# A change to a kernel

A Trainium2 kernel in Tile. Each change is traced through the code before it is run; then its result is given, and at the end why.

## The inputs

From the reference program:

~~~python
D_MODEL = 1024
BATCH = 1
SEQ = 512
DEPTH = 2
GRID_W = 64
CTX_LEN = 256
N_MOD = 6
NORM_EPS = 1e-6
MLA_HEADS = 8
MLA_Q_RANK = 384
MLA_KV_RANK = 256
MLA_NOPE = 64
MLA_ROPE = 32
MLA_V = 64
ROPE_THETA = 10000.0
Q_BLOCK = 128
GDN_HEADS = 4
GDN_DK = 64
GDN_DV = 64
GDN_CONV = 3
GDN_CHUNK = 64
GLA_HEADS = 4
GLA_DK = 32
GLA_DV = 64
GLA_GATE_RANK = 16
GLA_NORMALIZER = 16.0
GLA_CHUNK = 16
FFN_HIDDEN = 2560
FFN_CONV = 3
D_MIX = MLA_HEADS * MLA_V + GDN_HEADS * GDN_DV + GLA_HEADS * GLA_DV
GDN_QKV = GDN_HEADS * (2 * GDN_DK + GDN_DV)
IN_SIZES = (MLA_Q_RANK, MLA_KV_RANK, MLA_ROPE,
            GDN_QKV, GDN_HEADS * GDN_DV, 2 * GDN_HEADS, 2 * GDN_HEADS,
            GLA_HEADS * GLA_DK, GLA_HEADS * GLA_DK, GLA_HEADS * GLA_DV, GLA_HEADS * GLA_DV,
            2 * GLA_GATE_RANK)
IN_SPLITS = tuple(int(s) for s in np.cumsum(IN_SIZES)[:-1])
D_IN_PROJ = sum(IN_SIZES)
kernel_name = 'hybrid_mla_gdn_gla_dit_block'
F32 = jnp.float32
~~~

The reference program's inputs, by name, type and shape:

~~~text
x: float32 [1, 512, 1024]
c: float32 [1, 1024]
ctx: float32 [1, 256, 1024]
c_ctx: float32 [1024]
w_ada: float32 [2, 1024, 6144]
b_ada: float32 [2, 6144]
norm_mix_pre: float32 [2, 1024]
norm_mix_post: float32 [2, 1024]
norm_ffn_pre: float32 [2, 1024]
norm_ffn_post: float32 [2, 1024]
w_in: float32 [2, 1024, 2512]
mla_q_norm: float32 [2, 384]
mla_w_uq: float32 [2, 384, 768]
mla_kv_norm: float32 [2, 256]
mla_w_ukv: float32 [2, 256, 1024]
gdn_conv_w: float32 [2, 3, 768]
gdn_a_log: float32 [2, 2, 4]
gdn_dt_bias: float32 [2, 2, 4]
gdn_norm: float32 [2, 64]
gla_w_gk: float32 [2, 2, 16, 128]
gla_b_gk: float32 [2, 2, 128]
gla_norm: float32 [2, 64]
w_out: float32 [2, 1024, 1024]
ffn_w_in: float32 [2, 1024, 5120]
ffn_b_in: float32 [2, 5120]
ffn_conv_w: float32 [2, 3, 5120]
ffn_conv_b: float32 [2, 5120]
ffn_w_out: float32 [2, 2560, 1024]
~~~

## The kernel

This version passes the check below. Parts that the changes do not touch are left out, as marked.

~~~python
import math
from contextlib import ExitStack
import numpy as np
import concourse.bacc as bacc
import concourse.bass as bass
import concourse.tile as tile
from concourse import mybir
from concourse.bass_utils import run_bass_kernel_spmd
F32 = mybir.dt.float32
F32R = mybir.dt.float32r
U32 = mybir.dt.uint32
AF = mybir.ActivationFunctionType
ALU = mybir.AluOpType
AX = mybir.AxisListType.X
PSUM = bass.MemoryType.PSUM
D = 1024
KT = 8
T = 768
TC = 256
DEPTH = 2
EPS = 1e-6
TCK = dict(schedule_with_timeline_sim=True)
QR, KVR = 384, 256
FH = 2560
NJ = FH // 128
KW = 772
XS, CS = (256, 768), (0, 256)
P_BA, P_G1, P_G2, P_QN, P_KVN, P_CW, P_BGK, P_FBI, P_FCW, P_FCB, P_HN, P_N = \
    0, 48, 56, 64, 67, 69, 87, 89, 129, 249, 289, 291
P_PO, P_N = P_N, P_N + 16
PA = (0, 1, 3, 4, 6, 7)
WP = ((1, 1),)
SQB = 3
PD = 3
XT = (2, 0, 1, 0, 1, 0, 1, 0)
LM = 1
MOB = 1
HB = 14
NS = 2
R3, B3 = 0, 0
NF = 3
_C = {}
_cn = 0
for _n, _w in (("ident", 128), ("sel2", 2), ("bd64", 128), ("triF", 128), ("triR", 128), ("I64", 64), ("mL", 128),
               ("mA", 128), ("I32", 32), ("qm", 4), ("cmF", 4), ("cmR", 4), ("mb", 2), ("pc", 2),
               ("selkr", 128), ("glam", 448), ("hm", 4)):
    _C[_n] = (_cn, _cn + _w)
    _cn += _w
C_N = _cn
def constants():
    c = np.zeros((128, C_N), np.float32)
    def put(n, a):
        c[:, _C[n][0]:_C[n][1]] = np.asarray(a, np.float32).reshape(128, -1)
# ... lines 54 to 56 left out
    same = (p[:, None] // 64) == (p[None, :] // 64)
# ... lines 58 to 99 left out
class Net:
    def __init__(self, nc, tc, a, out, dbg=None, layers=DEPTH):
        self.nc, self.tc, self.a, self.out, self.dbg = nc, tc, a, out, dbg or {}
        self.uid, self.turn, self.ph = 0, {}, 0
        self.tags = "abcd"
        self.layers = layers
        with ExitStack() as es:
            self.es = es
            self.main()
    def nm(self, s):
        self.uid += 1
        return f"{s}_{self.uid}"
    def dump(self, name, ap):
        if name in self.dbg:
            self.nc.sync.dma_start(self.dbg[name], ap)
    def c(self, n):
        lo, hi = _C[n]
        return self.cst[:, lo:hi]
    def fm(self, col, n=1):
        return self.fmt[:, col:col + n]
    def dram(self, shape, tag, bufs=2):
        return self.dr.tile(shape, F32, name=self.nm(tag), tag=tag, bufs=bufs)
    def kt(self, dt=F32, name="k"):
        return self.F1.tile([128, KW], dt, name=self.nm(name), tag="k", bufs=4)
    def keep(self, tag):
        return self.F.tile([128, 512], F32, name=self.nm(tag), tag=tag, bufs=6)
    def ws(self, tag, n=512):
        return self.G.tile([128, n], F32, name=self.nm(tag), tag=tag, bufs=NF)
    def h2(self):
        return self.B.tile([128, 512], F32, name=self.nm("h"), tag="h", bufs=HB)
    def s1(self, pool=None):
        return (pool or self.B).tile([128, 256], F32, name=self.nm("s"), tag="s", bufs=4 if pool is None else 6)
    def bb(self):
        return self.ps.tile([128, 1024], F32, name=self.nm("bb"), tag="bb", bufs=2)
    def ab(self, tags=None):
        tags = tags or self.tags
        self.turn[tags] = n = self.turn.get(tags, -1) + 1
        t = tags[n % len(tags)]
        return self.ps.tile([128, 512], F32, name=self.nm(t), tag=t, bufs=1)
    def split(self, src, hi, lo, eng=None):
        self.nc.scalar.copy(hi, src)
        (eng or self.nc.vector).tensor_tensor(lo, src, hi.bitcast(F32), op=ALU.subtract)
    def raw(self):
        return self.W.tile([128, 1024], F32, name=self.nm("wr"), tag="wr", bufs=3)
    def wsplit(self, src, n=1024):
        raw = self.raw()
        self.nc.sync.dma_start(raw[:, :n], src)
        his, los = [], []
        for o in range(0, n, 512):
            w = min(512, n - o)
            hi = self.W.tile([128, 512], F32R, name=self.nm("wh"), tag="wh", bufs=3)
            lo = self.W.tile([128, 512], F32R, name=self.nm("wl"), tag="wl", bufs=3)
            self.split(raw[:, o:o + w], hi[:, :w], lo[:, :w], self.nc.gpsimd if (o // 512, self.ph) in WP else None)
            his.append(hi)
            los.append(lo)
        return his, los
    def mm(self, out, l, r, start, stop):
        self.nc.tensor.matmul(out, l, r, start=start, stop=stop)
    def transpose(self, out, src):
        self.nc.tensor.transpose(out, src, self.c("ident"))
    def fprod(self, ps, wh, wl, xh, xl, segs, nk, order=None):
        for a, b in segs:
            o = ps[:, 256 + a:256 + b]
            for n, k in enumerate(order or range(nk)):
                sl = slice((k % 4) * 128, (k % 4 + 1) * 128)
                w1, w0 = wh[k // 4][:, sl], wl[k // 4][:, sl]
                self.mm(o, w0, xh[k][:, a:b], n == 0, False)
                self.mm(o, w1, xl[k][:, a:b], False, False)
                self.mm(o, w1, xh[k][:, a:b], False, n == nk - 1)
    def rsqrt(self, out, ss, scale, bias):
        self.nc.scalar.activation(out, ss, AF.Sqrt, bias=bias, scale=scale)
        self.nc.vector.reciprocal(out, out)
    def small(self, n, tag, bufs=1, dt=F32):
        return self.S.tile([128, n], dt, name=self.nm(tag), tag=tag, bufs=bufs)
    def pool(self, name, side="left"):
        p = self.tc.tile_pool(name=name, bufs=1, side=side)
        return p, p.__enter__()
    @staticmethod
    def close(p):
        p.__exit__(None, None, None)
    def main(self):
        nc, tc, a = self.nc, self.tc, self.a
        ent = self.es.enter_context
        self.S = ent(tc.tile_pool(name="S", bufs=1))
        self.W = ent(tc.tile_pool(name="W", bufs=1))
        self.ps = ent(tc.tile_pool(name="ps", bufs=1, space=PSUM))
        self.dr = ent(tc.tile_pool(name="dr", bufs=1, space=bass.MemoryType.DRAM))
        S = self.S
        ct = S.tile([128, 256], F32, name="ct")
        nc.sync.dma_start(ct, a["cT"])
        self.cT = S.tile([128, 256], F32, name="cTs")
        nc.scalar.activation(self.cT, ct, AF.Silu)
        self.cst = S.tile([128, C_N], F32, name="cst")
        self.ones = S.tile([128, 128], F32, name="ones")
        nc.vector.memset(self.ones, 1.0)
        self.eps = S.tile([128, 2], F32, name="eps")
        nc.vector.memset(self.eps[:, 0:1], EPS)
# ... lines 197 to 203 left out
        Np, N = self.pool("N")
        self.bg = [self.ada(0, (0, 1), lambda: N.tile([128, 1024], F32, name=self.nm("aw"), tag="aw", bufs=8))]
        self.xt = []
        for k in range(KT):
            self.tick(XT[k])
            x = X.tile([128, T], F32, name=self.nm("x"), tag=f"x{k}")
            nc.sync.dma_start(x, a["xT"][k])
            self.xt.append(x)
        self.load_params(0)
        rbs = [self.rms(N, self.xt, *s) for s in (XS, CS)]
        self.tick(99)
        nc.sync.dma_start(self.cst[:, head:], a["cst"][:, head:])
        later = [self.ada(0, (2, 3, 4, 5))]
        for s, rb in zip((XS, CS), rbs):
# ... lines 218 to 222 left out
    def open_H(self):
        self.Hp, H = self.pool("H")
        self.hh = [H.tile([128, T], F32R, name=self.nm("hh"), tag=f"hh{k}") for k in range(KT)]
        self.hl = [H.tile([128, T], F32R, name=self.nm("hl"), tag=f"hl{k}") for k in range(KT)]
    def layer(self, l, later):
        nc, tc, a = self.nc, self.tc, self.a
        self.l = l
        self.last = last = l == DEPTH - 1
        self.osegs = [XS] if last else [XS, CS]
        self.otiles = [2, 3, 4, 5] if last else [2, 3, 4, 5, 0, 1]
        three = [(256, 512), (512, 768)] + ([] if last else [CS])
        self.rounds = three if last or B3 else [XS, CS]
# ... lines 235 to 241 left out
        self.krope = self.dram([128, T], "krope")
# ... lines 243 to 249 left out
        Ap, self.A = self.pool("A")
# ... lines 251 to 257 left out
        mh, ml = ([M.tile([128, T], F32R, name=self.nm(z), tag=f"{z}{i}") for i in range(KT)] for z in ("mh", "ml"))
        def mixed(i):
            f = ml[i][:, o:].bitcast(F32)
            nc.sync.dma_start(f, self.mix[i][:, o:])
            self.split(f, mh[i][:, o:], ml[i][:, o:])
        self.xt = []
        for k in range(KT):
            x = X.tile([128, T], F32, name=self.nm("x"), tag=f"x{k}")
# ... lines 266 to 272 left out
        for p in (A2p, Ap):
            self.close(p)
        for i in range(KT):
            self.dump(f"mix{i}_{l}", self.mix[i][:, o:])
        self.ph = 1
        self.tags = "abcd"
        self.open_H()
        Np, Y = self.pool("N")
        Yp, yl = self.pool("y")
        y = [yl.tile([128, T], F32, name=self.nm("y"), tag=f"y{m}") for m in range(KT)]
# ... lines 283 to 290 left out
        for k in range(KT):
            self.dump(f"xa{k}_{l}", self.xt[k][:, o:])
        self.close(Mp)
        self.ph = 2
        if not last:
            self.bg.append(self.ada(l + 1, range(6)))
        Up, U = self.pool("U", "right")
        if not last:
            self.xres = [self.dram([128, T], f"xres{k}", 1) for k in range(KT)]
        g = self.gate(1)
# ... lines 301 to 323 left out
    def load_params(self, l):
        nc, a = self.nc, self.a
        self.fmt = self.S.tile([128, P_N], F32, name=self.nm("fmt"), tag="fmt", bufs=2)
        nc.sync.dma_start(self.fmt, a["fm"][l])
        self.row = self.S.tile([128, 16], F32, name=self.nm("row"), tag="row", bufs=2)
        nc.sync.dma_start(self.row, a["rowp"][l].partition_broadcast(128))
        self.wgk = self.S.tile([32, 256], F32, name=self.nm("wgk"), tag="wgk", bufs=1)
        nc.sync.dma_start(self.wgk, a["wgk"][l])
    def coefs(self, s, r):
        nc, m = self.nc, self.modTs[self.l]
        sc, sh = self.small(8, f"msc{r}", 2), self.small(8, f"msh{r}", 2)
        b = self.fm(P_BA + 24 * s, 16)
        nc.vector.tensor_tensor(sh, m[:, 3 * s, :, r], b[:, 0:8], op=ALU.add)
        nc.vector.tensor_tensor(sc, m[:, 3 * s + 1, :, r], b[:, 8:16], op=ALU.add)
        nc.vector.scalar_tensor_tensor(sc, sc, 1.0, self.fm(P_G2 if s else P_G1, 8), op0=ALU.add, op1=ALU.mult)
        return sc, sh
    def gate(self, s):
        nc, m = self.nc, self.modTs[self.l]
        out = []
        for r in range(2):
            g = self.small(8, f"mg{r}", 2)
            nc.vector.tensor_tensor(g, m[:, 3 * s + 2, :, r], self.fm(P_BA + 24 * s + 16, 8), op=ALU.add)
            nc.vector.tensor_tensor(g, g, self.fm(P_PO + 8 * s, 8), op=ALU.mult)
            out.append(g)
        return out
    def tick(self, n):
        for _ in range(n):
            if self.bg:
                try:
                    next(self.bg[0])
                except StopIteration:
                    self.bg.pop(0)
    def ada(self, l, mods, raw=None):
        nc = self.nc
        if l not in self.modTs:
            self.modTs[l] = self.S.tile([128, 6, 8, 2], F32, name=self.nm("modT"), tag="modT", bufs=2)
        for m in mods:
            for h in range(4):
                c0 = m * 1024 + h * 256
                raws = []
                for k in range(2):
                    rt = (raw or self.raw)()
                    src = self.a["w_ada"][l, k * 512:(k + 1) * 512, c0:c0 + 256].rearrange("(k p) c -> p k c", p=128)
                    nc.sync.dma_start(rt.rearrange("p (k c) -> p k c", k=4), src)
                    raws.append(rt)
                pss = self.ab()
                for k in range(8):
                    q = 32 * (k % 4)
                    self.mm(pss[q:q + 32, :256], self.cT[:, k * 32:(k + 1) * 32], raws[k // 4][:, (k % 4) * 256:(k % 4 + 1) * 256], k < 4, k >= 4)
                part = self.W.tile([128, 256], F32, name=self.nm("part"), tag="part", bufs=2)
                nc.scalar.copy(part, pss[:, :256])
                for k in range(2):
                    self.mm(pss[:, 256 + 2 * k:258 + 2 * k], part[:, k * 128:(k + 1) * 128], self.c("sel2"), True, True)
                nc.vector.tensor_copy(self.modTs[l][:, m, 2 * h:2 * h + 2], pss[:, 256:260].rearrange("p (k r) -> p k r", r=2))
                yield
    def rms(self, N, src, a, b):
        nc, n = self.nc, b - a
        nt = n // 128
        def tile(tag, bufs):
            return N.tile([128, 512], F32, name=self.nm(tag), tag=tag, bufs=bufs)[:, :n]
        acc = [tile("acc", 4) for _ in range(2)]
        for k in range(KT):
            sq = acc[k] if k < 2 else tile("sq", SQB)
            nc.scalar.activation(sq, src[k][:, a:b], AF.Square)
            if k >= 2:
                (nc.vector, nc.gpsimd)[k % 2].tensor_tensor(acc[k % 2], acc[k % 2], sq, op=ALU.add)
        ps = self.ab()
        for t in range(nt):
            for i in range(2):
                self.mm(ps[:, t:t + 1], acc[i][:, t * 128:(t + 1) * 128], self.ones[:, 0:1], i == 0, i == 1)
        r = self.small(4, "rms", 4)[:, :nt]
        self.rsqrt(r, ps[:, :nt], 1.0 / D, self.eps[:, 0:1])
        dk = tile("sq", SQB)
        b3 = [128, nt, 128]
        nc.vector.tensor_tensor(dk.rearrange("p (t j) -> p t j", j=128), self.c("ident").unsqueeze(1).to_broadcast(b3),
                                r.unsqueeze(2).to_broadcast(b3), op=ALU.mult)
        ps = self.ab()
        self.mm(ps[:, :n], self.ones, dk, True, True)
        rb = tile("rb", 2)
        nc.scalar.copy(rb, ps[:, :n])
        return rb
    def post(self, N, s, seg, y, g=None):
        nc, (a, b) = self.nc, seg
        g = (g or self.gate(s))[1 if a < 256 else 0]
        rb = self.rms(N, y, a, b)
        for k in range(KT):
            yk, xk = y[k][:, a:b], self.xt[k][:, a:b]
            nc.vector.scalar_tensor_tensor(yk, yk, g[:, k:k + 1], rb, op0=ALU.mult, op1=ALU.mult)
            (nc.vector, nc.gpsimd)[k % 2].tensor_tensor(xk, xk, yk, op=ALU.add)
    def prenorm(self, N, s, seg, rb=None):
        nc, (a, b) = self.nc, seg
        sc, sh = self.coefs(s, 1 if a < 256 else 0)
        rb = self.rms(N, self.xt, a, b) if rb is None else rb
        for k in range(KT):
            v = N.tile([128, 512], F32, name=self.nm("v"), tag="sq", bufs=SQB)[:, :b - a]
# ... lines 419 to 428 left out
    def project_in(self, later):
        nc, l, last = self.nc, self.l, self.last
        w = self.a["w_in"][l]
        XC = [XS, CS]
        o = 256 if last else 0
        def fmt(i, segs=XC):
            wh, wl = self.wsplit(w[i])
            ps = self.bb()
            self.fprod(ps, wh, wl, self.hh, self.hl, segs, KT)
            self.tick(1)
            return ps
        def gate(x):
            for i in range(2):
                ps = fmt(14 + 2 * x + i, self.osegs)
                m = self.kt(name="zg")
                nc.scalar.activation(m[:, o:T], ps[:, 256 + o:], AF.Silu)
                nc.gpsimd.tensor_scalar(m[:, o:T], m[:, o:T], self.fm(P_HN + x), 1.0, op0=ALU.mult, op1=ALU.mult)
                nc.sync.dma_start(self.zd[x][:, i, o:], m[:, o:T])
        def tok(pool, tag):
            return pool.tile([128, 6, 256], F32, name=self.nm(tag), tag=tag)
# ... lines 449 to 467 left out
        def gdn(m):
            dst = dsts[m]
            for i in range(2):
# ... lines 471 to 473 left out
                for a, b in segs:
# ... lines 475 to 481 left out
                    if m != 1:
                        sq = self.F1.tile([128, 512], F32, name=self.nm("sq"), tag="sq", bufs=2)
# ... lines 484 to 504 left out
        for dst, i, segs, oo in ((self.gkd, 7, XC, 0), (self.gqd, 8, self.osegs, o)):
# ... lines 506 to 523 left out
        self.cq, self.ckv = [], []
        self.rr = self.small(12, "rr", 2)
        for lst, n, base, pcol, segs, oo in ((self.ckv, 2, 9, P_KVN, XC, 0), (self.cq, 3, 11, P_QN, self.osegs, o)):
# ... lines 527 to 547 left out
        ab = self.small(96, "abt")
# ... lines 549 to 555 left out
        ab = ab.rearrange("p (t e) -> p t e", e=16)
        av, bv = ab[:, :, 0:8], ab[:, :, 8:16]
        sh = [128, 6, 8]
        def sm(tag):
            return self.small(48, tag).rearrange("p (t e) -> p t e", e=8)
# ... lines 561 to 564 left out
        nc.scalar.activation(e, e, AF.Ln, bias=1.0)
        nc.vector.scalar_tensor_tensor(g, z, 0.0, e, op0=ALU.max, op1=ALU.add)
        na = self.small(8, "na")
# ... lines 568 to 570 left out
        nc.scalar.activation(be, bv, AF.Exp, scale=-1.0)
        nc.vector.tensor_scalar(be, be, 1.0, None, op0=ALU.add)
        nc.vector.reciprocal(be, be)
        ps = self.ab()
# ... lines 575 to 587 left out
        for src, dst in ((eg, self.egs), (ek, self.eks)):
# ... lines 589 to 597 left out
        ps = self.ab()
# ... lines 599 to 605 left out
    def rstep(c):
        return 3 - c if c < 4 else 15 - c
    def conv_silu(self, ps, col, segs):
        nc = self.nc
        u, y = self.kt(name="u"), self.kt(name="cy")
        self.padded(u, ps, segs)
        lo = 258 if len(segs) == 1 else 0
# ... lines 613 to 616 left out
        nc.vector.scalar_tensor_tensor(yv, u[:, lo:lo + n], w[0], yv, op0=ALU.mult, op1=ALU.add)
        nc.vector.scalar_tensor_tensor(yv, u[:, lo + 2:lo + 2 + n], w[2], yv, op0=ALU.mult, op1=ALU.add)
        nc.scalar.activation(yv, yv, AF.Silu)
        return y
    def padded(self, u, ps, segs, bias=None):
        nc = self.nc
        if CS in segs:
            nc.gpsimd.memset(u[:, 0:1], 0.0)
        nc.gpsimd.memset(u[:, 257:259], 0.0)
        if XS in segs:
            nc.gpsimd.memset(u[:, 771:772], 0.0)
        for a, b in segs:
            o = 1 if a == 0 else 3
            if bias is None:
                nc.scalar.copy(u[:, a + o:b + o], ps[:, 256 + a:256 + b])
            else:
                nc.scalar.activation(u[:, a + o:b + o], ps[:, 256 + a:256 + b], AF.Identity, bias=bias)
    def gdn_prep(self, qtok, ssv):
        nc, last = self.nc, self.last
        o = 2 if last else 0
        nc.scalar.activation(ssv[:, 0], ssv[:, 0], AF.Sqrt, bias=self.eps[:, 0:1])
        nc.scalar.activation(ssv[:, 1, o:], ssv[:, 1, o:], AF.Sqrt, bias=self.eps[:, 1:2], scale=64.0)
        nc.vector.reciprocal(ssv[:, 0], ssv[:, 0])
        nc.vector.reciprocal(ssv[:, 1, o:], ssv[:, 1, o:])
        self.KQ, self.AT, self.TT = [None] * 6, [None] * 6, [None] * 6
        for n, t in enumerate((0, 1, 2, 5, 3, 4)):
            nx = 1 if (last and t < 2) else 2
            self.gt = "bcd"[n % NF]
            ps = self.ab(self.gt)
            for x in range(nx):
                z = (self.ktok, qtok)[x][:, t]
                zv = z.rearrange("p (h d) -> p h d", d=64)
                nc.gpsimd.tensor_tensor(zv, zv, ssv[:, x, t].unsqueeze(2).to_broadcast([128, 4, 64]), op=ALU.mult)
                for i in range(2):
                    self.transpose(ps[:, (2 * i + x) * 128:(2 * i + x + 1) * 128], z[:, i * 128:(i + 1) * 128])
            kq = self.keep("kq")
            self.KQ[t] = kq.rearrange("p (i x c) -> p i x c", i=2, x=2)
            nc.scalar.copy(self.KQ[t][:, :, :nx], ps.rearrange("p (i x c) -> p i x c", i=2, x=2)[:, :, :nx])
            self.gdn_tile(t)
    def bd(self, out, src, mask, eng=None):
        n = src.shape[1]
        s = src.unsqueeze(2).to_broadcast([128, n, 4, 32])
        m = mask.unsqueeze(1).unsqueeze(3).to_broadcast([128, n, 4, 32])
        (eng or self.nc.vector).tensor_tensor(out.rearrange("p (e q j) -> p e q j", e=n, q=4), s, m, op=ALU.mult)
    def gdn_tile(self, t):
# ... lines 662 to 665 left out
        KQ = self.KQ[t]
        gct = self.gc[:, t].unsqueeze(2).to_broadcast([128, 8, 64])
        E = self.ws("e")
        Ev = E.rearrange(v8, e=8)
        nc.gpsimd.tensor_tensor(Ev, self.c("I64").unsqueeze(1).to_broadcast([128, 8, 64]), gct, op=ALU.mult)
        ps = self.ab(self.gt)
        self.mm(ps, self.c("bd64"), E, True, True)
        nc.vector.tensor_tensor(Ev, ps.rearrange(v8, e=8), gct, op=ALU.subtract)
# ... lines 674 to 676 left out
        L = self.ws("l")
# ... lines 678 to 683 left out
        if need_o:
            A = self.AT[t] = self.keep("at")
# ... lines 686 to 694 left out
            def hv(z):
                return z.rearrange("p (d x y j) -> p d x y j", d=2, x=2, y=2)[:, :, :, h2]
# ... lines 697 to 703 left out
        Q = self.ws("s", 256)
# ... lines 705 to 707 left out
        def products(out, lhs, rhs):
            for e in range(8):
                for q in range(4):
                    r = slice(32 * q, 32 * q + 32)
                    self.mm(out(r, e), lhs[r, e], rhs(r, e), True, True)
# ... lines 713 to 727 left out
        ps = self.ab(self.gt)
        yv = ps[:, :256].rearrange(v8, e=8)
        xv = ps[:, 256:].rearrange(v8, e=8)
        Y = self.ws("y", 256)
# ... lines 732 to 739 left out
        TT = self.TT[t] = self.keep("tt")
# ... lines 741 to 758 left out
    def gdn_scan(self):
        nc, l, last = self.nc, self.l, self.last
        Sb = self.C.tile([128, 2, 2, 128], F32, name=self.nm("Sb"), tag="Sb")
# ... lines 762 to 765 left out
        def s1():
            return self.s1(self.C)
        for n in range(12):
# ... lines 769 to 806 left out
            if need_o:
# ... lines 808 to 819 left out
                if m > n:
                    ost[n] = self.C.tile([128, 256], F32, name=self.nm("ost"), tag="ost", bufs=4)
# ... lines 822 to 833 left out
    def gates(self, i, pieces):
        zt = (self.B if i else self.C).tile([128, 2, 256], F32, name=self.nm("zt"), tag="zt", bufs=2)
        o = 0
        for a, b in pieces:
            self.nc.sync.dma_start(zt[:, :, o:o + b - a], self.zd[i][:, :, a:b])
            o += b - a
        return zt
    def ungates(self, zt, i, pieces):
        o = 0
        for a, b in pieces:
            self.nc.sync.dma_start(self.md[i][:, :, a:b], zt[:, :, o:o + b - a])
            o += b - a
# ... lines 846 to 852 left out
        nc.gpsimd.tensor_tensor(ov, ov, ss.unsqueeze(2).to_broadcast([128, 4, 64]), op=ALU.mult)
        ps = self.ab("cd" if i else "bc")
# ... lines 855 to 860 left out
    def gla(self):
        nc, last = self.nc, self.last
        SC = -1.0 / 16
        c64 = "p (c j) -> p c j"
        ident, hm, hp = self.c("ident"), self.c("hm"), self.c("mb")
        St = self.B.tile([128, 2, T], F32, name=self.nm("St"), tag="St")
        self.gv = self.B.tile([128, 6, 256], F32, name=self.nm("gv"), tag="gv")
# ... lines 868 to 872 left out
        for a, b in (CS, XS):
            n, nt = b - a, (b - a) // 128
            nch, ch0, t0 = n // 64, a // 64, a // 128
            def seg():
                return self.h2()[:, :n]
            def load(d):
                z = seg()
                nc.sync.dma_start(z[:d.shape[0]], d[:, a:b])
                return z
# ... lines 882 to 906 left out
            def totb(d):
                return tot[:, d * 12 + ch0:d * 12 + ch0 + nch].unsqueeze(2).to_broadcast(t3)
            for d in range(2):
# ... lines 910 to 921 left out
                U = self.h2()
# ... lines 923 to 950 left out
            def two():
                t = self.B.tile([128, 1024], F32, name=self.nm("q2"), tag="q2", bufs=3)
                return t[:, :2 * n].rearrange("p (y c) -> p y c", y=2)
# ... lines 954 to 956 left out
            A = self.B.tile([128, 1024], F32, name=self.nm("A"), tag="A")
            nc.gpsimd.memset(A, 0.0)
            for li, w in enumerate((32, 16, 8, 4, 2, 1, 0)):
                x = self.B.tile([128, 1024], F32, name=self.nm("x"), tag="x", bufs=2)
# ... lines 961 to 1019 left out
    def mla_project(self, A1):
        nc, l, last = self.nc, self.l, self.last
        XC = [XS, CS]
        o = 256 if last else 0
        ident = self.c("ident")
        def at(tag, bufs, dt=F32, n=T):
            return A1.tile([128, n], dt, name=self.nm(tag), tag=tag, bufs=bufs)
        def load(lst, tag, o):
            hi, lo = [], []
            for d in lst:
                f = self.raw()
                nc.sync.dma_start(f[:, o:T], d[:, o:])
                h_, l_ = at(tag + "h", len(lst), F32R), at(tag + "l", len(lst), F32R)
                self.split(f[:, o:T], h_[:, o:], l_[:, o:])
                hi.append(h_)
                lo.append(l_)
            return hi, lo
        kvh, kvl = load(self.ckv, "kv", 0)
        cqh, cql = load(self.cq, "cq", o)
        rk, rq = self.rr[:, 0:6], self.rr[:, 6:12]
        self.srq = self.small(6, "srq", 2)
        t0 = o // 128
        nc.vector.tensor_scalar(self.srq[:, t0:], rq[:, t0:], 96.0 ** -0.5, None, op0=ALU.mult)
        rkb = at("tab", 1)
        ps = self.bb()
        for t in range(6):
            dk = at("dk", 2, n=128)
            nc.gpsimd.tensor_scalar(dk, ident, rk[:, t:t + 1], 1.0, op0=ALU.mult, op1=ALU.mult)
            self.mm(ps[:, 256 + t * 128:384 + t * 128], self.ones, dk, True, True)
        nc.scalar.copy(rkb, ps[:, 256:])
        self.V = []
        wh, wl = self.wsplit(self.a["w_uv"][l])
        for t in range(6):
            ps = self.ab()
            ts = slice(t * 128, (t + 1) * 128)
            for k in range(2):
                self.mm(ps, kvl[k][:, ts], wh[k], k == 0, False)
                self.mm(ps, kvh[k][:, ts], wl[k], False, False)
                self.mm(ps, kvh[k][:, ts], wh[k], False, k == 1)
            v = self.A.tile([128, 512], F32, name=self.nm("V"), tag=f"V{t}")
            nc.scalar.mul(v, ps, rk[:, t:t + 1])
            self.V.append(v)
        self.Kd, self.Qd = [], []
        for p in range(4):
            wh, wl = self.wsplit(self.a["w_uk"][l, p], 256)
            ps = self.bb()
            self.fprod(ps, wh, wl, kvh, kvl, XC, 2)
# ... lines 1067 to 1071 left out
        for e in range(2):
            rope = at("tab", 1)
            nc.sync.dma_start(rope, self.a["rope"][e])
            for p in range(4):
# ... lines 1076 to 1080 left out
                d = self.dram([128, T], f"Qd{p}{e}")
                nc.sync.dma_start(d[:, o:], f[:, o:])
                self.Qd.append(d)
    def attention(self, A2, mh, ml, mixed):
        nc, l, last = self.nc, self.l, self.last
        XC = [XS, CS]
        o = 256 if last else 0
        ident = self.c("ident")
        def at(tag, bufs, dt=F32, n=T):
            return A2.tile([128, n], dt, name=self.nm(tag), tag=tag, bufs=bufs)
        def raw(d, o):
            f = self.raw()
            nc.sync.dma_start(f[:, o:T], d[:, o:])
            return f
        nope = (slice(0, 64), slice(64, 128))
        sets = []
        kr = raw(self.krope, 0)
        for i in range(2):
            K = [[at(f"K{i}{e}{z}", 1, F32R) for z in range(2)] for e in range(2)]
            for e in range(2):
                rs = nope[1 - e]
                self.split(kr[rs, :T], K[e][0][rs], K[e][1][rs])
            sets.append(K)
        for p in range(4):
            f = raw(self.Kd[p], 0)
            Q, K = [], sets[p % 2]
            for e in range(2):
                rs = nope[e]
                self.split(f[rs, :T], K[e][0][rs], K[e][1][rs])
            for e in range(2):
                f = raw(self.Qd[4 * e + p], o)
                qh, ql = at(f"Q{e}h", 2, F32R), at(f"Q{e}l", 2, F32R)
                self.split(f[:, o:T], qh[:, o:], ql[:, o:])
                Q.append((qh, ql))
            mo = at("mo", MOB)
            for t in self.otiles:
                ts = slice(t * 128, (t + 1) * 128)
# ... lines 1118 to 1120 left out
                PT, dgs = [], []
                for e in range(2):
                    ps = self.bb()
                    for i, (q_, k_) in enumerate(((1, 0), (0, 1), (0, 0))):
                        for a, b in segs:
                            self.mm(ps[:, 256 + a:256 + b], Q[e][q_][:, ts], K[e][k_][:, a:b], i == 0, i == 2)
                    sc = ps[:, 256:256 + w]
                    st = self.small(3, "ast", 6)
                    nc.vector.reduce_max(st[:, 0:1], sc, axis=AX)
                    nc.vector.scalar_tensor_tensor(st[:, 0:1], st[:, 0:1], -1.0, self.srq[:, t:t + 1], op0=ALU.mult, op1=ALU.mult)
                    P = at("P", 4)
# ... lines 1132 to 1148 left out
                for j in range(nk):
                    for e in range(2):
                        h = 2 * p + e
                        self.mm(po[64 * e:64 * e + 64, :128], self.V[j][:, h * 64:(h + 1) * 64], PT[e][:, j * 128:(j + 1) * 128], j == 0, j == nk - 1)
                for e in range(2):
                    self.mm(po[64 * e:64 * e + 64, 128:256], self.ones[:, :64], dgs[e], True, True)
                rd = at("rd", 2, n=128)
                nc.scalar.copy(rd, po[:, 128:256])
                nc.vector.tensor_tensor(mo[:, ts], po[:, :128], rd, op=ALU.mult)
                if p >= PD:
                    self.split(mo[:, ts], mh[p][:, ts], ml[p][:, ts])
# ... lines 1160 to 1162 left out
    def ffn(self, U, ys, tail):
        nc, l, a = self.nc, self.l, self.a
        g = {}
        def ut(tag, bufs):
            return U.tile([128, KW], F32, name=self.nm(tag), tag=tag, bufs=bufs)
        def hidden(j, segs):
            lo, hi = 0 if CS in segs else 258, 770 if XS in segs else 256
            n = hi - lo
            z = []
            for i in (j, NJ + j):
                wh, wl = self.wsplit(a["ffn_w_in"][l, i])
                ps = self.bb()
                self.fprod(ps, wh, wl, self.hh, self.hl, segs, KT)
                u, y = ut("u", 2), ut("y", 3)
                self.padded(u, ps, segs, self.fm(P_FBI + i))
                yv = y[:, lo:hi]
                cw = [self.fm(P_FCW + 3 * i + x) for x in range(3)]
                nc.gpsimd.tensor_scalar(yv, u[:, lo + 1:lo + 1 + n], cw[1], self.fm(P_FCB + i), op0=ALU.mult, op1=ALU.add)
                nc.vector.scalar_tensor_tensor(yv, u[:, lo:lo + n], cw[0], yv, op0=ALU.mult, op1=ALU.add)
                nc.vector.scalar_tensor_tensor(yv, u[:, lo + 2:lo + 2 + n], cw[2], yv, op0=ALU.mult, op1=ALU.add)
                z.append(y)
                self.tick(1)
            nc.scalar.activation(z[1][:, lo:hi], z[1][:, lo:hi], AF.Silu)
            nc.vector.tensor_tensor(z[0][:, lo:hi], z[0][:, lo:hi], z[1][:, lo:hi], op=ALU.mult)
            if j not in g:
                g[j] = [U.tile([128, T], F32R, name=self.nm("g"), tag=t, bufs=5) for t in ("gh", "gl")]
            gh, gl = g[j]
            for s, e in segs:
                d = 2 if s else 0
                self.split(z[0][:, s + d:e + d], gh[:, s:e], gl[:, s:e])
        def back(q, segs):
            js = range(4 * q, 4 * q + 4)
            gh, gl = [g[j][0] for j in js], [g[j][1] for j in js]
            for m in range(0, KT, 2):
                wh, wl = self.wsplit(a["ffn_w_out"][l, q, m // 2])
                for i in range(2):
# ... lines 1199 to 1204 left out
                    else:
                        nc.vector.tensor_tensor(y, y, p, op=ALU.add)
                self.tick(1)
        for j in range(NJ):
            if NS <= j or self.last:
                hidden(j, self.osegs)
            elif j == 0:
                for seg in self.osegs:
                    for i in range(NS):
                        hidden(i, [seg])
            if j % 4 == 0 and j:
# ... lines 1216 to 1220 left out
def pack(inputs):
    f = {k: np.asarray(v) for k, v in inputs.items()}
    L = DEPTH
    out = {"xT": np.concatenate([f["ctx"][0], f["x"][0]]).T.reshape(8, 128, T), "cst": constants(), "rope": rope_tables()}
    ct = np.zeros((128, 8, 32), np.float32)
# ... lines 1226 to 1229 left out
    def fmj(a):
        return a.reshape(L, -1, 128).transpose(0, 2, 1)
# ... lines 1232 to 1234 left out
    out["fm"] = np.concatenate([fmj(f["b_ada"]), fmj(f["norm_mix_pre"]), fmj(f["norm_ffn_pre"]), fmj(f["mla_q_norm"]),
                                fmj(f["mla_kv_norm"]), cw, f["gla_b_gk"].transpose(0, 2, 1), fmj(f["ffn_b_in"]), fcw,
                                fmj(f["ffn_conv_b"]), np.stack([np.tile(f[n], (1, 2)) for n in ("gdn_norm", "gla_norm")], 2),
# ... lines 1238 to 1245 left out
    cq, ckv, kr, qkv, z, a, b, gq, gk, gv, gg, lr = (w[:, :, o[i]:o[i + 1]] for i in range(12))
# ... lines 1247 to 1257 left out
    kv = f["mla_w_ukv"].reshape(L, 256, 8, 128)
# ... lines 1259 to 1264 left out
def rope_perm():
    return np.concatenate([np.arange(8, 16), np.arange(0, 8), np.arange(24, 32), np.arange(16, 24)])
def kernel(**inputs):
    arrays = pack(inputs)
    nc = bacc.Bacc("TRN2", target_bir_lowering=False, num_devices=1)
    a = {n: nc.dram_tensor(f"in_{n}", v.shape, mybir.dt.from_np(v.dtype), kind="ExternalInput").ap() for n, v in arrays.items()}
    out = nc.dram_tensor("out", (D, 512), F32, kind="ExternalOutput").ap()
    with tile.TileContext(nc, **TCK) as tc:
        Net(nc, tc, a, out)
    r = run_bass_kernel_spmd(nc, [{f"in_{n}": v for n, v in arrays.items()}], core_ids=[0])
    return np.ascontiguousarray(r.results[0]["out"].T).reshape(1, 512, D)
~~~

## The check

Each version is built for the chip and then run in the instruction-level simulator with its race detector on. The run must end, and the outputs must be finite and agree with the reference within bounds. A version can fail by a data race, a semaphore race, a deadlock, NaN or inf, wrong values, a read of memory that it has not written, or a refusal by the build. The simulator fills memory that was never written with NaN and refuses most reads of bytes that still belong to an earlier tile. Tile gives a tile its slot at its first write; tiles of one tag take their slots in the order in which the code first writes them, while other ready work may be reordered; a deadlock over slots is found when the kernel is built.

## Change 1, to the kernel above

~~~diff
--- before.py
+++ after.py
@@ -37,6 +37,10 @@
 MOB = 1
 HB = 14
 NS = 2
+NL = 2
+SQ0, MG, PR = 1, 1, 1
+ACB, RBB = 4, 2
+WB, RB = 3, 2
 R3, B3 = 0, 0
 NF = 3
 _C = {}
@@ -147,8 +151,8 @@
         his, los = [], []
         for o in range(0, n, 512):
             w = min(512, n - o)
-            hi = self.W.tile([128, 512], F32R, name=self.nm("wh"), tag="wh", bufs=3)
-            lo = self.W.tile([128, 512], F32R, name=self.nm("wl"), tag="wl", bufs=3)
+            hi = self.W.tile([128, 512], F32R, name=self.nm("wh"), tag="wh", bufs=WB)
+            lo = self.W.tile([128, 512], F32R, name=self.nm("wl"), tag="wl", bufs=WB)
             self.split(raw[:, o:o + w], hi[:, :w], lo[:, :w], self.nc.gpsimd if (o // 512, self.ph) in WP else None)
             his.append(hi)
             los.append(lo)
@@ -157,9 +161,9 @@
         self.nc.tensor.matmul(out, l, r, start=start, stop=stop)
     def transpose(self, out, src):
         self.nc.tensor.transpose(out, src, self.c("ident"))
-    def fprod(self, ps, wh, wl, xh, xl, segs, nk, order=None):
+    def fprod(self, ps, wh, wl, xh, xl, segs, nk, order=None, off=256):
         for a, b in segs:
-            o = ps[:, 256 + a:256 + b]
+            o = ps[:, off + a:off + b]
             for n, k in enumerate(order or range(nk)):
                 sl = slice((k % 4) * 128, (k % 4 + 1) * 128)
                 w1, w0 = wh[k // 4][:, sl], wl[k // 4][:, sl]
@@ -185,10 +189,9 @@
         self.ps = ent(tc.tile_pool(name="ps", bufs=1, space=PSUM))
         self.dr = ent(tc.tile_pool(name="dr", bufs=1, space=bass.MemoryType.DRAM))
         S = self.S
-        ct = S.tile([128, 256], F32, name="ct")
-        nc.sync.dma_start(ct, a["cT"])
         self.cT = S.tile([128, 256], F32, name="cTs")
-        nc.scalar.activation(self.cT, ct, AF.Silu)
+        nc.sync.dma_start(self.cT, a["cT"])
+        nc.scalar.activation(self.cT, self.cT, AF.Silu)
         self.cst = S.tile([128, C_N], F32, name="cst")
         self.ones = S.tile([128, 128], F32, name="ones")
         nc.vector.memset(self.ones, 1.0)
@@ -275,7 +278,7 @@
         for i in range(KT):
             self.dump(f"mix{i}_{l}", self.mix[i][:, o:])
         self.ph = 1
-        self.tags = "abcd"
+        self.tags = "ab" if last and NL else "abcd"
         self.open_H()
         Np, Y = self.pool("N")
         Yp, yl = self.pool("y")
@@ -292,6 +295,7 @@
             self.dump(f"xa{k}_{l}", self.xt[k][:, o:])
         self.close(Mp)
         self.ph = 2
+        self.tags = "abcd"
         if not last:
             self.bg.append(self.ada(l + 1, range(6)))
         Up, U = self.pool("U", "right")
@@ -381,25 +385,29 @@
         nt = n // 128
         def tile(tag, bufs):
             return N.tile([128, 512], F32, name=self.nm(tag), tag=tag, bufs=bufs)[:, :n]
-        acc = [tile("acc", 4) for _ in range(2)]
+        if SQ0:
+            nc.scalar.activation(self.small(1, "sq0"), self.eps[:, 0:1], AF.Sqrt)
+        acc = [tile("acc", ACB) for _ in range(2)]
         for k in range(KT):
             sq = acc[k] if k < 2 else tile("sq", SQB)
             nc.scalar.activation(sq, src[k][:, a:b], AF.Square)
             if k >= 2:
                 (nc.vector, nc.gpsimd)[k % 2].tensor_tensor(acc[k % 2], acc[k % 2], sq, op=ALU.add)
+        if MG:
+            nc.vector.tensor_tensor(acc[0], acc[0], acc[1], op=ALU.add)
+            acc = acc[:1]
         ps = self.ab()
         for t in range(nt):
-            for i in range(2):
-                self.mm(ps[:, t:t + 1], acc[i][:, t * 128:(t + 1) * 128], self.ones[:, 0:1], i == 0, i == 1)
+            for i, z in enumerate(acc):
+                self.mm(ps[:, t:t + 1], z[:, t * 128:(t + 1) * 128], self.ones[:, 0:1], i == 0, i == len(acc) - 1)
         r = self.small(4, "rms", 4)[:, :nt]
         self.rsqrt(r, ps[:, :nt], 1.0 / D, self.eps[:, 0:1])
-        dk = tile("sq", SQB)
-        b3 = [128, nt, 128]
-        nc.vector.tensor_tensor(dk.rearrange("p (t j) -> p t j", j=128), self.c("ident").unsqueeze(1).to_broadcast(b3),
-                                r.unsqueeze(2).to_broadcast(b3), op=ALU.mult)
         ps = self.ab()
-        self.mm(ps[:, :n], self.ones, dk, True, True)
-        rb = tile("rb", 2)
+        for t in range(nt):
+            self.mm(ps[:, t * 128:(t + 1) * 128], r[:, t:t + 1].to_broadcast([128, 128]), self.c("ident"), True, True)
+        if PR:
+            return ps[:, :n]
+        rb = tile("rb", RBB)
         nc.scalar.copy(rb, ps[:, :n])
         return rb
     def post(self, N, s, seg, y, g=None):
@@ -618,7 +626,7 @@
         nc.vector.scalar_tensor_tensor(yv, u[:, lo + 2:lo + 2 + n], w[2], yv, op0=ALU.mult, op1=ALU.add)
         nc.scalar.activation(yv, yv, AF.Silu)
         return y
-    def padded(self, u, ps, segs, bias=None):
+    def padded(self, u, ps, segs, bias=None, off=256):
         nc = self.nc
         if CS in segs:
             nc.gpsimd.memset(u[:, 0:1], 0.0)
@@ -628,9 +636,9 @@
         for a, b in segs:
             o = 1 if a == 0 else 3
             if bias is None:
-                nc.scalar.copy(u[:, a + o:b + o], ps[:, 256 + a:256 + b])
+                nc.scalar.copy(u[:, a + o:b + o], ps[:, off + a:off + b])
             else:
-                nc.scalar.activation(u[:, a + o:b + o], ps[:, 256 + a:256 + b], AF.Identity, bias=bias)
+                nc.scalar.activation(u[:, a + o:b + o], ps[:, off + a:off + b], AF.Identity, bias=bias)
     def gdn_prep(self, qtok, ssv):
         nc, last = self.nc, self.last
         o = 2 if last else 0
@@ -1152,7 +1160,7 @@
                         self.mm(po[64 * e:64 * e + 64, :128], self.V[j][:, h * 64:(h + 1) * 64], PT[e][:, j * 128:(j + 1) * 128], j == 0, j == nk - 1)
                 for e in range(2):
                     self.mm(po[64 * e:64 * e + 64, 128:256], self.ones[:, :64], dgs[e], True, True)
-                rd = at("rd", 2, n=128)
+                rd = at("rd", RB, n=128)
                 nc.scalar.copy(rd, po[:, 128:256])
                 nc.vector.tensor_tensor(mo[:, ts], po[:, :128], rd, op=ALU.mult)
                 if p >= PD:
@@ -1165,16 +1173,23 @@
         g = {}
         def ut(tag, bufs):
             return U.tile([128, KW], F32, name=self.nm(tag), tag=tag, bufs=bufs)
-        def hidden(j, segs):
+        def start(i, ps, off, seg):
+            wh, wl = self.wsplit(a["ffn_w_in"][l, i])
+            self.fprod(ps, wh, wl, self.hh, self.hl, [seg], KT, None, off)
+        def hidden(j, segs, begun=None):
             lo, hi = 0 if CS in segs else 258, 770 if XS in segs else 256
             n = hi - lo
             z = []
             for i in (j, NJ + j):
-                wh, wl = self.wsplit(a["ffn_w_in"][l, i])
-                ps = self.bb()
-                self.fprod(ps, wh, wl, self.hh, self.hl, segs, KT)
+                if begun:
+                    ps, off = begun[i]
+                    start(i, ps, off, self.rounds[1])
+                else:
+                    wh, wl = self.wsplit(a["ffn_w_in"][l, i])
+                    ps, off = self.bb(), 256
+                    self.fprod(ps, wh, wl, self.hh, self.hl, segs, KT)
                 u, y = ut("u", 2), ut("y", 3)
-                self.padded(u, ps, segs, self.fm(P_FBI + i))
+                self.padded(u, ps, segs, self.fm(P_FBI + i), off)
                 yv = y[:, lo:hi]
                 cw = [self.fm(P_FCW + 3 * i + x) for x in range(3)]
                 nc.gpsimd.tensor_scalar(yv, u[:, lo + 1:lo + 1 + n], cw[1], self.fm(P_FCB + i), op0=ALU.mult, op1=ALU.add)
@@ -1206,8 +1221,16 @@
                         nc.vector.tensor_tensor(y, y, p, op=ALU.add)
                 self.tick(1)
         for j in range(NJ):
-            if NS <= j or self.last:
-                hidden(j, self.osegs)
+            if NS <= j:
+                hidden(j, self.osegs, begun if self.last and j < NL else None)
+            elif self.last:
+                if j == 0:
+                    begun = {}
+                    for n in range(NL):
+                        for i in (n, NJ + n):
+                            begun[i] = (self.bb(), 256) if len(begun) < 2 else (self.ab("cd"), -256)
+                            start(i, *begun[i], self.rounds[0])
+                hidden(j, self.osegs, begun if j < NL else None)
             elif j == 0:
                 for seg in self.osegs:
                     for i in range(NS):
~~~

### Trace

1. The diff in order.
 - Constants: `NL`, `SQ0`, `MG`, `PR` (switches), `ACB, RBB = 4, 2`, `WB, RB = 3, 2` (the old buffer counts under names).
 - `wsplit`: tags "wh" and "wl" take `WB`, still 3.
 - `fprod`: column offset `off`, default 256.
 - `main`: the SiLU of cT becomes in place, and tile ct goes.
 - `layer`: tags "ab" for the first part of the last layer's second half, then "abcd" again.
 - `rms`: a warm-up Sqrt into "sq0", a merge of the two accumulators, broadcast matmuls in place of dk, and with `PR` a return of the PSUM slice itself.
 - `padded`: `off`, default 256.
 - `attention`: tag "rd" takes `RB`, still 2.
 - `ffn`: `start`, `begun`, and for the last layer two tiles "bb" and tiles "c" and "d" begun early.

2. `WB` = 3 and `RB` = 2 equal the old literals. `off=256` reproduces the old slices for every caller that does not pass it. Those hunks change no address.

3. The cT hunk: `nc.sync.dma_start(self.cT, a["cT"])` writes all 256 columns, then `activation(self.cT, self.cT, AF.Silu)` reads and writes the same elements. Tile tracks the RAW from the DMA, and ada's matmuls read after the activation. Input and output coincide exactly, so no element is read after a different one overwrote it.

4. The arithmetic of rms. For XS, n = 512 and nt = 4. `acc[0]` += `acc[1]` on VectorE after both chains, and then one matmul per t with start and stop both true. Column t of `ps` receives the sum over 128 partitions for 128 tokens, as before. `r` is [128, 4].
 The new matmul has lhsT = `r[:, t:t+1].to_broadcast([128,128])` and rhs = ident: out[i, j] = sum over p of r[p]·ident[p, j] = r[j] for all i. That is the row broadcast formerly made by ones and dk. For CS, nt = 2 gives the same. The four outputs lie in disjoint columns of one bank; each start clears bits only, and no group accumulates later, so the values stay.
 The warm-up reads `self.eps[:, 0:1]`, written by the memset in `main`. Its output has no reader, so nothing depends on its value.

5. Engines for a PSUM return. In `post`, `scalar_tensor_tensor(yk, yk, g[:, k:k + 1], rb, ...)` is on VectorE, with one tensor input from PSUM; the Trainium skill's PSUM page permits one such input. The following add, which alternates to gpsimd, reads only xk and yk. In `prenorm` the lines that read rb are left out, so their engine is not settled here.

6. The lifetime of the returned slice. Formerly `rb = tile("rb", 2)` copied the result to SBUF and released the PSUM bank at once. With `PR` = 1 the bank stays occupied until the last reader of rb. Tags a to d have `bufs=1`, one bank each. Question: does anything need that bank before rb can be read?

7. In `main`, `self.bg = [self.ada(0, (0, 1), ...)]` holds 2 × 4 = 8 units, each with one `self.ab()` and one yield. The loop `self.tick(XT[k])` with XT = (2,0,1,0,1,0,1,0) runs 5 units. If no left-out line draws from `ab`, they take a, b, c, d, a.
 Then `rbs = [self.rms(N, self.xt, *s) for s in (XS, CS)]`. XS: sums in b, rb in c. CS: sums in d, rb in a. Both rb's are held, with no reader written yet.
 Then `self.tick(99)` runs the last three units: unit 6 in b, unit 7 in c, unit 8 in d. Bank b is free once the XS rsqrt has read the sums. Unit 7 needs c, which still belongs to the XS rb.

8. Does the starting offset matter? With XS sums at t, the rb's are at t+1 and t+3 modulo 4, and the three units take t, t+1, t+2. The second of them meets the XS rb whatever t is. A left-out change of the tag set before this point is not seen; the default is `self.tags = "abcd"`.

9. Can the XS rb be released without unit 7? Its readers are in `prenorm`, called after `tick(99)` with `rb` given. `coefs(0, r)` forms `sc` from `m[:, 3 * s + 1, :, r]`, which is mod 1 with all 8 columns. Units 5 to 8 write mod 1, two columns each: `self.modTs[l][:, m, 2*h:2*h+2]`. Unit 7 is m = 1, h = 2 and writes columns 4 and 5. So `sc` waits for unit 7.

10. Could all eight rb reads still run without `sc`? The per-k tile is `v = N.tile(... tag="sq", bufs=SQB)` with SQB = 3. The lines around it are left out. Where v's write takes sc, not one read can run. Where v is x·rb alone and the modulation follows, v of k = 0, 1, 2 can be written, but v of k = 3 needs the slot of k = 0, whose consumer, the modulation into hh and hl, needs `sc`. Either form leaves at least the reads of k = 3 to 7 behind `sc`. Only a v consumed without sc would escape, and a modulated prenorm gives v no such evident use.

11. The cycle is therefore: unit 7's matmul into c waits for the release of the XS rb; that release waits for prenorm's later rb reads; those wait for `sc`; `sc` waits for unit 7's copy into modT. Other ready work cannot break it, since no other slot of tag c exists. In the earlier code the scalar copy into "rb" released the bank before this point.

12. The remaining places. `begun`: with NL = NS = 2 it is set at j = 0 when `self.last`; the `NS <= j` branch short-circuits to None. Tiles for i = 0 and 20 are bb at offset 256; i = 1 and 21 are c and d at −256. `rounds[0]` = (256, 512) maps to columns 512:768 of bb or 0:256 of c and d; `rounds[1]` maps to 768:1024 or 256:512. All lie in range and in one bank, and the second start comes after the first group closed. `padded` reads `off + 256` to `off + 768`, both halves. Whether a later rms wants c or d while they are held depends on left-out lines of ffn and layer; the cycle in step 11 comes in layer 0.

13. Forecast: the build should find the slot cycle on bank c during the first prenorm of layer 0, on every schedule. A lesser possibility is an earlier refusal, should a left-out prenorm line read rb on gpsimd.

Verdict before the run: it deadlocks (chance of passing: 5 in 100).

### Result

The version deadlocked.

~~~text
DeadlockException: Deadlock detected!
Tile wgk_2198_13092 (needed by I-13093, InstDMACopy from kernel.py::335) is waiting for a slot of tag 'wgk' of pool 'S' (bufs=1); all of that tag's slots are held by wgk_48_212.
Tile wh_148_597 (needed by I-599, InstTensorCopy from kernel.py::144) is waiting for a slot of tag 'wh' of pool 'W' (bufs=3); all of that tag's slots are held by wh_119_448, wh_121_452, wh_146_593.
Tile wr_175_822 (needed by I-823, InstDMACopy from kernel.py::371) is waiting for a slot of tag 'wr' of pool 'W' (bufs=3); all of that tag's slots are held by wr_145_591, wr_157_677, wr_169_763.
Tile na_2346_13748 (needed by I-13749, InstActivation from kernel.py::576) is waiting for a slot of tag 'na' of pool 'S' (bufs=1); all of that tag's slots are held by na_134_535.
Tile c_79_308 (needed by I-309, InstMatmult from kernel.py::161) is waiting for a slot of tag 'c' of pool 'ps' (bufs=1); all of that tag's slots are held by c_60_247.
If the tiles on a line above must be live at the same time, raise bufs= for their tag or give some of them another tag.
  line 1295, in kernel: with tile.TileContext(nc, **TCK) as tc:
~~~

## Trying a fix

Steps 7 to 11 found it: `c_60_247` is the XS `rb` returned from PSUM, and `c_79_308`, wanted by I-309, is unit 7's `pss` inside `self.tick(99)`. The repair must free the bank before that tick; only `main` holds `rb` across ticks in printed code.

~~~diff
--- before.py
+++ after.py
@@ -214,5 +214,5 @@
             self.xt.append(x)
         self.load_params(0)
-        rbs = [self.rms(N, self.xt, *s) for s in (XS, CS)]
+        rbs = [self.rms(N, self.xt, *s, held=True) for s in (XS, CS)]
         self.tick(99)
         nc.sync.dma_start(self.cst[:, head:], a["cst"][:, head:])
@@ -381,5 +381,5 @@
                 nc.vector.tensor_copy(self.modTs[l][:, m, 2 * h:2 * h + 2], pss[:, 256:260].rearrange("p (k r) -> p k r", r=2))
                 yield
-    def rms(self, N, src, a, b):
+    def rms(self, N, src, a, b, held=False):
         nc, n = self.nc, b - a
         nt = n // 128
@@ -406,5 +406,5 @@
         for t in range(nt):
             self.mm(ps[:, t * 128:(t + 1) * 128], r[:, t:t + 1].to_broadcast([128, 128]), self.c("ident"), True, True)
-        if PR:
+        if PR and not held:
             return ps[:, :n]
         rb = tile("rb", RBB)
~~~

Both early results are copied to tag "rb", whose two slots hold exactly two tiles as in the passing kernel, so c is free before unit 7. Every other `rms` call keeps the PSUM return and is read straight after. Pool N regains only space it had before. The remaining risk is a fault hidden behind this one: left-out prenorm lines reading `rb`, or banks c and d kept by `begun` in the last layer. Chance of passing: 83 in 100.

The patched version passed the check.

The pass confirms that copying the two early results cures the fault. It gives up their direct PSUM return; the switches stay on, though no run tested `SQ0` or `MG` alone, and the patched version was not run on a chip. "must free the bank before that tick" is too strong: finishing the first `ada` before `rms` would also avoid the wait. "read straight after" guesses at left-out `prenorm` lines.

## Why change 1 failed

The deciding rule is that a tag with `bufs=1` gives its slot to a later tile only after the last use of the earlier one, and that tiles of the tag take it in the order of the code. The message shows the slot of tag `c` still held by the earlier tile. Before the change, `nc.scalar.copy(rb, ps[:, :n])` was that last reader. It needed no modulation data, so the bank never depended on the units still to be issued.

On a chip. The build stops while the instructions are being ordered, so no program exists and nothing reaches a chip.

The trace in hindsight. The verdict was right, and by the real cause. Steps 7 to 9 and 11 decided it, and they hold. Step 10 rested on the left-out body of `prenorm`; the deadlock supports its conclusion that some reads stay behind `sc`, but not which of its two forms applies. The doubt in step 13 about a gpsimd read of PSUM is not borne out: the patched version keeps the PSUM return for the `rms` call inside `prenorm`, and it passed.

To carry over. When a helper stops copying out of PSUM and returns the bank, follow the tag of that bank from that call to the result's last reader, and check whether any allocation in between that needs the same slot leads to something the reader needs. With more buffers the same cycle can close once all of the tag's slots are held.
